# A change to a kernel

A Trainium2 kernel in Tile. Each change is traced through the code before it is run; then its result is given, and at the end why.

## The inputs

From the reference program:

~~~python
D_MODEL = 1024
BATCH = 1
SEQ = 512
DEPTH = 2
GRID_W = 64
N_HEADS = 16
HEAD_DIM = D_MODEL // N_HEADS
NA_ROWS = 8
NA_COLS = 16
NA_QCOLS = NA_COLS
NA_KCOLS = 2 * NA_COLS
GQA_KV_HEADS = 4
GQA_GROUP = N_HEADS // GQA_KV_HEADS
Q_BLOCK = 128
ROPE_THETA = 10000.0
ROPE_PAIRS = HEAD_DIM // 4
N_GROUPS = 4
EXPERTS_PER_GROUP = 8
N_EXPERTS = N_GROUPS * EXPERTS_PER_GROUP
TOP_K = 2
D_EXPERT = D_MODEL // 2
MOE_BLOCK = 128
N_MIXERS = 2
N_NA_LAYERS = (DEPTH + 1) // 2
N_GQA_LAYERS = DEPTH // 2
DEEPNORM_ALPHA = (2 * DEPTH) ** 0.25
DEEPNORM_BETA = (8 * DEPTH) ** -0.25
ADA_INIT = 0.2
LN_EPS = 1e-5
RMS_EPS = 1e-6
kernel_name = "hybrid_natten_gqa_hmoe_deepnorm"
_drawn_inputs = setup_inputs
def setup_inputs(seed: int = 0) -> dict:
    key = jax.random.key(seed)
    ks = jax.random.split(key, 20)
    f32 = jnp.float32
    D = D_MODEL
    inv = D ** -0.5
    kvd = GQA_KV_HEADS * HEAD_DIM
    def nrm(k, shape, scale):
        return jax.random.normal(k, shape, f32) * scale
    na_cols = jnp.concatenate([jnp.ones((2 * D,), f32), jnp.full((D,), DEEPNORM_BETA, f32)])
    gqa_cols = jnp.concatenate([jnp.ones((D + kvd,), f32), jnp.full((kvd,), DEEPNORM_BETA, f32)])
    return {
        "x": nrm(ks[0], (BATCH, SEQ, D), 1.0),
        "c": nrm(ks[1], (BATCH, D), 1.0),
        "ada_w": nrm(ks[2], (DEPTH, D, 6 * D), ADA_INIT * inv),
        "ada_b": nrm(ks[3], (DEPTH, 6 * D), 0.01),
        "ln_g": 1.0 + nrm(ks[4], (DEPTH, 2, D), 0.01),
        "ln_b": nrm(ks[5], (DEPTH, 2, D), 0.01),
        "na_w_qkv": nrm(ks[6], (N_NA_LAYERS, D, 3 * D), inv) * na_cols,
        "na_rpb": nrm(ks[7], (N_NA_LAYERS, N_HEADS, 2 * NA_ROWS - 1, 2 * NA_COLS - 1), 0.1),
        "na_w_o": nrm(ks[8], (N_NA_LAYERS, D, D), inv * DEEPNORM_BETA),
        "gqa_w_qkv": nrm(ks[9], (N_GQA_LAYERS, D, D + 2 * kvd), inv) * gqa_cols,
        "gqa_q_norm": 1.0 + nrm(ks[10], (N_GQA_LAYERS, HEAD_DIM), 0.01),
        "gqa_k_norm": 1.0 + nrm(ks[11], (N_GQA_LAYERS, HEAD_DIM), 0.01),
        "gqa_w_o": nrm(ks[12], (N_GQA_LAYERS, D, D), inv * DEEPNORM_BETA),
        "moe_w_group": nrm(ks[13], (DEPTH, D, N_GROUPS), inv),
        "moe_b_group": nrm(ks[14], (DEPTH, N_GROUPS), 0.01),
        "moe_w_expert": nrm(ks[15], (DEPTH, D, N_EXPERTS), inv),
        "moe_b_expert": nrm(ks[16], (DEPTH, N_EXPERTS), 0.01),
        "moe_w_gate": nrm(ks[17], (DEPTH, N_EXPERTS, D, D_EXPERT), inv),
        "moe_w_up": nrm(ks[18], (DEPTH, N_EXPERTS, D, D_EXPERT), inv),
        "moe_w_down": nrm(ks[19], (DEPTH, N_EXPERTS, D_EXPERT, D), (D_EXPERT ** -0.5) * DEEPNORM_BETA),
    }
def setup_inputs(seed=0):
    import zlib
    import numpy as np
    out = dict(_drawn_inputs(seed))
    spreads = {}
    factors = {'ada_b': 3.914,
     'na_rpb': 8.0,
     'gqa_q_norm': 26.347,
     'gqa_k_norm': 27.419,
     'moe_b_group': 6.971,
     'moe_b_expert': 6.032}
    for name, (base, spread) in spreads.items():
        noise = np.random.default_rng([zlib.crc32(name.encode()), seed]).standard_normal(out[name].shape)
        drawn = base * np.exp(spread * noise) if base else spread * noise
        out[name] = __import__('jax').numpy.asarray(drawn.astype(out[name].dtype))
    for name, factor in factors.items():
        out[name] = (out[name] * factor).astype(out[name].dtype)
    return out
~~~

## The kernel

This version passes the check below. Parts that the changes do not touch are left out, as marked.

~~~python
import numpy as np
from contextlib import ExitStack
import concourse.bass as bass
import concourse.tile as tile
from concourse import mybir
from concourse.bass import ds
F32 = mybir.dt.float32
F32R = mybir.dt.float32r
BF16 = mybir.dt.bfloat16
I32 = mybir.dt.int32
AF = mybir.ActivationFunctionType
OP = mybir.AluOpType
AX = mybir.AxisListType
PSUM = bass.MemoryType.PSUM
P = 128
D = 1024
S = 512
NT = S // P
KD = D // P
H = 16
HD = 64
E = 32
F = 512
CAP = 64
NITEM = 16
DEPTH = 2
ALPHA = (2 * DEPTH) ** 0.25
LN_EPS = 1e-5
# ... lines 29 to 37 left out
class Trunk:
    def __init__(self, ctx, tc, a, out, dbg=None):
# ... lines 40 to 43 left out
        take = lambda n: [rest.pop(0) for _ in range(n)]
# ... lines 45 to 54 left out
    def plan(self):
        a, wl = self.a, self.wl
        def add(key, ap, dst=None):
# ... lines 58 to 65 left out
        def xs(c0, c1):
            for t in range(NT):
                direct(("x", t, c0), a["x"][t][:, c0:c1], self.X[t][:, c0:c1])
# ... lines 69 to 72 left out
        for g in range(4):
            aq(g // 2, g % 2)
            aq(2 + g // 2, g % 2)
            if g == 0:
                for l in range(DEPTH):
# ... lines 78 to 96 left out
        for l in range(DEPTH):
# ... lines 98 to 120 left out
    def slots(self, l, pool):
        self.extra.append(pool)
        self.xend = self.wend[l]
        return len(self.extra)
    def close_x(self):
        assert all(n == 0 for _, n in self.wt.values())
# ... lines 127 to 153 left out
    def rstd(self, pool, v, n, eps, extra, tag, out=None):
        nc = self.nc
        t = pool.tile([P, n], F32, name=tag + "t", bufs=2)
        nc.vector.tensor_scalar(t, v, eps, None, op0=OP.add)
        r = pool.tile([P, n], F32, name=tag + "r", bufs=2)
        nc.scalar.activation(r, t, AF.Ln)
        nc.scalar.activation(r, r, AF.Exp, scale=-0.5)
        u = pool.tile([P, n], F32, name=tag + "u", bufs=2)
        if n == 1:
            nc.vector.scalar_tensor_tensor(u, r, t, r, op0=OP.mult, op1=OP.mult)
        else:
            nc.vector.tensor_tensor(u, r, r, op=OP.mult)
            nc.vector.tensor_tensor(u, u, t, op=OP.mult)
        nc.vector.tensor_scalar(u, u, -0.5 * extra, 1.5 * extra, op0=OP.mult, op1=OP.add)
        out = r if out is None else out
        nc.vector.tensor_tensor(out, r, u, op=OP.mult)
        return out
    def mm(self, out, l, r, start, stop, **kw):
        self.nc.tensor.matmul(out, l, r, start=start, stop=stop, **kw)
    def tr(self, out, in_):
        self.nc.tensor.transpose(out, in_, self.ident)
    def act_table(self, name):
        self.tc.keep_in_program_order(self.nc.scalar.preload_act_table_set(name))
    def split(self, pool, src, shape, bufs):
        nc = self.nc
        h = pool.tile(list(shape), F32R, name="wh", bufs=bufs)
        lo = pool.tile(list(shape), F32R, name="wl", bufs=bufs)
        nc.scalar.activation(h, src, AF.Copy)
        nc.gpsimd.tensor_tensor(lo, src, h.bitcast(F32), op=OP.subtract)
        return h, lo
    def run(self):
        tc, nc, ctx, a = self.tc, self.nc, self.ctx, self.a
        cst = ctx.enter_context(tc.tile_pool(name="cst", bufs=1))
        self.wpool = ctx.enter_context(tc.tile_pool(name="wp", bufs=NWB))
        ctx.enter_context(tc.manual_schedule(engines={mybir.EngineType.SP}))
        self.X = [cst.tile([P, D], F32, name=f"X{t}") for t in range(NT)]
        self.mod = [cst.tile([P, F], F32, name=f"mod{l}") for l in range(DEPTH)]
        self.col = [cst.tile([P, 4, KD], F32, name=f"col{l}") for l in range(DEPTH)]
        def const(name, *shape):
            return name, cst.tile([P, *shape], F32, name="c_" + name)
        self.early = [const("c", KD), const("ident", P), const("indc", NR)]
        self.late = [const("lnc", DEPTH, 4, KD), const("iota64", CAP), const("iom", E)]
        self.late += [const(f"rb{l}", 36) for l in range(DEPTH)] + [const(f"wr{l}", KD, 36) for l in range(DEPTH)]
        self.cT, self.ident, self.indc = (t for _, t in self.early)
        self.lnc, self.iota64, self.iom = (t for _, t in self.late[:3])
        self.rb, self.wr = [t for _, t in self.late[3:5]], [t for _, t in self.late[5:7]]
# ... lines 200 to 202 left out
        for l in range(DEPTH):
# ... lines 204 to 220 left out
    def row(self, ps, l, j):
        self.mm(ps, bcast(self.indc[:, j:j + 1], [P, P]), self.mod[l], True, True)
    def dve_ada(self, pool, pp, l, j, n=3):
        nc = self.nc
        acc = pool.tile([P, F], F32, name="dacc", bufs=n)
        for h in range(2):
            w = self.W(("ada", l, j, h)).rearrange("p (k n) -> p k n", k=4)
            for k in range(4):
                s = self.csil[:, 4 * h + k:4 * h + k + 1]
                if h == 0 and k == 0:
                    nc.vector.tensor_scalar(acc, w[:, k, :], s, None, op0=OP.mult)
                else:
                    nc.vector.scalar_tensor_tensor(acc, w[:, k, :], s, acc, op0=OP.mult, op1=OP.add)
        self.accs.append((j, acc))
# ... lines 235 to 237 left out
    def flush(self, pp):
        n, l = 32 * len(self.accs), self.accl
        if n:
            ps = pp.tile([P, F], F32, name="pt")
            for i, (j, acc) in enumerate(self.accs):
                self.mm(ps[32 * i:32 * i + 32], self.Zo[:, 32 - j:64 - j], acc, True, True, tile_position=(0, 32 * i))
# ... lines 244 to 250 left out
    def transp(self, k, pp, tag):
        ps = pp.tile([P, S], F32, name=tag, **({"bufs": 2} if tag == "pt" else {}))
        for t in range(NT):
            self.tr(ps[:, 128 * t:128 * t + 128], self.X[t][:, 128 * k:128 * k + 128])
        return ps
    def put_hT(self, k, ps, hH, hL, sc, sh, pool, act):
        nc = self.nc
        nc.scalar.activation(hH[:, k, :], ps, AF.Identity, scale=sc[:, k:k + 1], bias=sh[:, k:k + 1])
        f = pool.tile([P, S], F32, name="hf", bufs=2)
        if act:
            nc.scalar.activation(f, ps, AF.Identity, scale=sc[:, k:k + 1], bias=sh[:, k:k + 1])
        else:
            nc.vector.tensor_scalar(f, ps, sc[:, k:k + 1], sh[:, k:k + 1], op0=OP.mult, op1=OP.add)
        nc.vector.tensor_tensor(hL[:, k, :], f, hH[:, k, :].bitcast(F32), op=OP.subtract)
    def mixer0(self, oT, right):
# ... lines 266 to 269 left out
        with tc.tile_pool(reuse_waits="tile", name="v0", bufs=1) as vp:
            V = vp.tile([P, NT, D], F32, name="V")
            V6 = vp.tile([P, NT - 1, D], F32, name="V6")
            ht = tc.tile_pool(reuse_waits="tile", name="ht0", bufs=1, side="right")
            hp = ht.__enter__()
            hH = hp.tile([P, KD, S], F32R, name="hTH")
            hL = hp.tile([P, KD, S], F32R, name="hTL")
            with tc.tile_pool(reuse_waits="tile", name="m0", bufs=1) as pool, tc.tile_pool(reuse_waits="tile", name="m0p", bufs=1, space=PSUM) as pp:
                self.values(pool, pp, ad, hH, hL, V, V6)
            with tc.tile_pool(reuse_waits="tile", name="n0", bufs=1) as pool, tc.tile_pool(reuse_waits="tile", name="n0p", bufs=2, space=PSUM) as pp:
                def done():
                    self.flush(pp)
                    ht.__exit__(None, None, None)
                    ads.close()
                self.neighbours(pool, pp, ad, hH, hL, V, V6, oT, done)
                w = self.split_wo(0, right("wh", 4))
                self.ada_cols(pp, self.mod[0], self.col[0], ((2, 8, 1.0), (3, 6, 0.0)), "pt")
# ... lines 287 to 293 stand in the diff
        for z, x in zip(hk, w):
            wH[z] = pool.tile([P, 2048], F32R, name=f"w{self.nh}")
            wL[z] = self.W(("wl", l, *z), True)
            self.free.append(0)
            for k in range(4):
                c = slice(512 * k, 512 * k + 512)
                nc.scalar.activation(wH[z][:, c], x[:, c], AF.Copy)
                eng = nc.gpsimd if l or k % 2 else nc.vector
                eng.tensor_tensor(wL[z][:, c], x[:, c], wH[z][:, c].bitcast(F32), op=OP.subtract)
        return wH, wL
    def values(self, pool, pp, ad, hH, hL, V, V6):
        nc = self.nc
        Z = pool.tile([P, KD, 36], F32, name="Z")
# ... lines 307 to 310 left out
        for l in range(DEPTH):
# ... lines 312 to 314 left out
        nc.scalar.activation(csil, self.cT, AF.Exp, scale=-1.0)
# ... lines 316 to 321 left out
        def first(g):
# ... lines 323 to 325 left out
            for j in (j0, 2 + j0):
# ... lines 327 to 332 left out
                if j == j0:
                    for k in (2 * g, 2 * g + 1):
                        xT[k] = pool.tile([P, S], F32, name="xT", bufs=4)
                        px = self.transp(k, pp, "tx")
                        if k % 2:
                            nc.scalar.activation(xT[k], px, AF.Copy)
# ... lines 339 to 346 left out
            k2 = slice(2 * g, 2 * g + 2)
# ... lines 348 to 351 left out
        def project(acc, wh, wl, k, c):
            for t in range(NT):
                ts = slice(128 * t, 128 * t + 128)
                self.mm(acc[t], hH[:, k, ts], wh[:, c], k == 0, False)
                self.mm(acc[t], hH[:, k, ts], wl[:, c], False, False)
                self.mm(acc[t], hL[:, k, ts], wh[:, c], False, k == KD - 1)
# ... lines 358 to 365 left out
        for h in range(2):
            acc = [pp.tile([P, S], F32, name="pj", bufs=4) for _ in range(NT)]
            for g in range(4):
                if h == 0 and 0 < g < 3:
                    first(g + 1)
                (wh, wl), whl = whl, halves(h + g // 3, (g + 1) % 4) if h + g < 4 else None
                for k in range(2):
                    project(acc, wh, wl, 2 * g + k, slice(512 * k, 512 * k + 512))
            if h == 0:
                self.late_consts()
            c = slice(512 * h, 512 * h + 512)
            for t in range(NT):
                nc.vector.tensor_copy(V[:, t, c], acc[t])
                if t < NT - 1:
                    nc.scalar.activation(V6[0:64, t, c], acc[t][64:128], AF.Copy)
                if t:
                    nc.scalar.activation(V6[64:128, t - 1, c], acc[t][0:64], AF.Copy)
        for z in self.vada[0] + self.vada[1]:
            self.dve_ada(ad, pp, *z)
    def neighbours(self, pool, pp, ad, hH, hL, V, V6, oT, done):
        nc, a = self.nc, self.a
        wqk = {}
        def project(i):
            qk = []
            for n in range(2):
                if i % 2 == 0:
                    wqk[n] = self.W(("qk", n, i // 2)).rearrange("p (k n) -> p k n", k=KD)
                wh, wl = self.split(pool, wqk[n][:, :, 128 * (i % 2):128 * (i % 2) + 128], [P, 1024], 3)
                wh, wl = (z.rearrange("p (k n) -> p k n", k=KD) for z in (wh, wl))
                ps = pp.tile([P, S], F32, name="pj")
                for k in range(KD):
                    self.mm(ps, wh[:, k], hH[:, k, :], k == 0, False)
                    self.mm(ps, wh[:, k], hL[:, k, :], False, False)
# ... lines 399 to 402 left out
                else:
                    nc.scalar.activation(qk[n], ps, AF.Copy)
            return qk
        def attention(i, q, k):
            bias = {}
            po = pp.tile([P, 4, P], F32, name="po", bufs=1)
            rz = pool.tile([P, 4, 2], F32, name="rz", bufs=2)
            for b in range(4):
                k0, ty = (0, 64, 192, 256)[b], (0, 1, 1, 2)[b]
                if ty not in bias:
                    bias[ty] = pool.tile([P, 2, 256], F32, name="bias", bufs=4)
                    nc.scalar.dma_start(bias[ty], a["nab"][i, ty])
                pr = pool.tile([P, 2, 256], F32, name="pr", bufs=3)
                s = pool.tile([P, 1, 2], F32, name="st", bufs=6)
                pss = [pp.tile([P, 256], F32, name="ps", bufs=3) for _ in range(2)]
                for h in range(2):
                    r = slice(64 * h, 64 * h + 64)
                    self.mm(pss[h], q[r, 128 * b:128 * b + 128], k[r, k0:k0 + 256], True, True)
                for h in range(2):
                    nc.vector.tensor_tensor_reduce(out=pr[:, h, :], in0=pss[h], in1=bias[ty][:, h, :], scale=-1.0,
                                                   scalar=3.0e38, op0=OP.add, op1=OP.min, accum_out=s[:, 0, h:h + 1])
                for h in range(2):
                    nc.scalar.activation(pr[:, h, :], pr[:, h, :], AF.Exp, bias=s[:, 0, h:h + 1], scale=-1.0,
# ... lines 426 to 431 left out
                nc.scalar.activation(t, pt, AF.Copy)
                for kt in range(2):
                    for h in range(2):
                        hs = slice(128 * i + 64 * h, 128 * i + 64 * h + 64)
# ... lines 436 to 449 left out
    def mixer1(self, st):
# ... lines 451 to 455 left out
        with tc.tile_pool(reuse_waits="tile", name="m1", bufs=1) as pool, tc.tile_pool(reuse_waits="tile", name="m1p", bufs=2, space=PSUM) as pp:
            rt = pool.tile([P, 4, NT, HD], F32, name="rt")
# ... lines 458 to 469 left out
            acc = [pp.tile([P, 4, HD], F32, name="pj", bufs=4) for t in range(NT)]
            for k in range(KD):
                self.put_hT(k, self.transp(k, pp, "pt"), hH, hL, c1[:, 0], c1[:, 1], pool, True)
                wh, wl = whl[k // 4]
                c = slice(256 * (k % 4), 256 * (k % 4) + 256)
                for t in range(NT):
                    ts = slice(128 * t, 128 * t + 128)
                    po = acc[t].rearrange("p h d -> p (h d)")
                    self.mm(po, hH[:, k, ts], wh[:, c], k == 0, False)
                    self.mm(po, hH[:, k, ts], wl[:, c], False, False)
                    self.mm(po, hL[:, k, ts], wh[:, c], False, k == KD - 1)
            def proj(key):
                w = self.W(key)
                hl = [self.split(pool, w[:, 1024 * x:1024 * x + 1024], [P, 1024], 4) for x in range(2)]
                for t in range(NT):
                    ts = slice(128 * t, 128 * t + 128)
                    ps = pp.tile([P, 4, HD], F32, name="pj", bufs=4)
                    po = ps.rearrange("p h d -> p (h d)")
                    for k in range(KD):
                        c = slice(256 * (k % 4), 256 * (k % 4) + 256)
                        wh, wl = hl[k // 4]
                        self.mm(po, hH[:, k, ts], wh[:, c], k == 0, False)
                        self.mm(po, hH[:, k, ts], wl[:, c], False, False)
                        self.mm(po, hL[:, k, ts], wh[:, c], False, k == KD - 1)
                    yield t, ps
            def rope(ps, t, which, ss):
                sq = pool.tile([P, 4, HD], F32, name="sq", bufs=1)
                nc.scalar.activation(sq, ps, AF.Square)
                nc.vector.tensor_reduce(ss[:, t, :], sq, axis=AX.X, op=OP.add)
# ... lines 499 to 508 left out
            def root(ss, extra, n, tag):
                v = pool.tile([P, n * 4], F32, name="v" + tag, bufs=2)
                nc.vector.tensor_scalar(v, ss, 1.0 / HD, None, op0=OP.mult)
                return self.rstd(pool, v, n * 4, RMS_EPS, extra, tag).rearrange("p (a b) -> p a b", a=n)
            ss = pool.tile([P, NT, 4], F32, name="ss", bufs=2)
            kk = {}
            for t, ps in enumerate(acc):
# ... lines 516 to 518 left out
            r = root(ss.rearrange("p a b -> p (a b)"), 1.0, NT, "rs")
            for t in range(NT):
                nc.vector.tensor_tensor(kk[t], kk[t], bcast(r[:, t, :, None], [P, 4, HD]), op=OP.mult)
                kd = pool.tile([P, 2, 4, 2, HD], F32R, name="kd", bufs=1)
                for d in range(2):
                    nc.scalar.activation(kd[:, 0, :, d, :], kk[t], AF.Copy)
                nc.vector.tensor_tensor(kd[:, 1, :, 0, :], kk[t], kd[:, 0, :, 0, :].bitcast(F32), op=OP.subtract)
                nc.gpsimd.tensor_tensor(kd[:, 1, :, 1, :], kk[t], kd[:, 0, :, 1, :].bitcast(F32), op=OP.subtract)
                for n in range(2):
# ... lines 528 to 532 left out
                    else:
                        nc.scalar.activation(kHL[n][:, :, 128 * t:128 * t + 128], pt, AF.Copy)
            for t, ps in proj(("kv", 1)):
                nc.scalar.activation(V[:, t, :], ps, AF.Copy)
            for c in range(4):
                h = c // 2
                if c % 2 == 0:
                    pg = pp.tile([P, F], F32, name="pg", bufs=1)
                    self.row(pg, 0, 16 + h)
                    pb = pp.tile([P, F], F32, name="pb", bufs=1)
                    self.row(pb, 0, 18 + h)
                for t in range(2 * (c % 2), 2 * (c % 2) + 2):
                    x = self.X[t][:, 512 * h:512 * h + 512]
# ... lines 546 to 553 left out
                if c < 3:
                    r = root(ss.rearrange("p a b -> p (a b)"), HD ** -0.5, NT, "rs")
                for t in range(NT):
# ... lines 557 to 559 left out
                    nc.scalar.activation(qd[:, :, 0, :], qq[t], AF.Copy)
                    nc.vector.tensor_tensor(qd[:, :, 1, :], qq[t], qd[:, :, 0, :].bitcast(F32), op=OP.subtract)
# ... lines 562 to 564 left out
                    nc.scalar.activation(qS[c][:, t], pt, AF.Copy)
        def attention(t, pool, pp, oT):
            for i in range(2):
                PT = []
                rz = pool.tile([P, 4, 2], F32, name="rz", bufs=3)
                for x in range(2):
# ... lines 571 to 573 left out
                    for j in range(4):
                        ps = pp.tile([P, S], F32, name="ps", bufs=3)
# ... lines 576 to 578 left out
                        nc.vector.tensor_reduce(s[:, 0:1], ps, axis=AX.X, op=OP.max, negate=True)
                        pr = pool.tile([P, S], F32, name="pr", bufs=4)
                        nc.scalar.activation(pr, ps, AF.Exp, bias=s[:, 0:1], accum_out=rz[:, j, x:x + 1])
# ... lines 582 to 586 left out
                        else:
                            nc.scalar.activation(pT[:, :, j, :], pt, AF.Copy)
# ... lines 589 to 595 left out
                nc.scalar.activation(oH, o, AF.Copy)
                nc.gpsimd.tensor_tensor(oL, o, oH.bitcast(F32), op=OP.subtract)
        return attention
    def scaled(self, pool, pp, dst, po, rz):
# ... lines 600 to 607 left out
        nc.scalar.activation(r, pt, AF.Copy)
# ... lines 609 to 611 left out
    def layer(self, l):
        nc, a, tc, X = self.nc, self.a, self.tc, self.X
        st = ExitStack()
        with ExitStack() as xs:
            rs = ExitStack()
            def right(n, bufs=1, stack=xs):
                return stack.enter_context(tc.tile_pool(reuse_waits="tile", name=f"{n}{l}", bufs=bufs, side="right"))
            if l:
                attention = self.mixer1(st)
                wh = right("wh", 4)
            else:
                ot = right("ot", 2)
                no = self.slots(l, ot)
                oT = [ot.tile([P, 2048], F32, name=f"w{no}").rearrange("p (k n) -> p k n", k=4) for _ in range(2)]
                w = self.mixer0(oT, right)
            wk = right("wk", 1, rs)
            pp = rs.enter_context(tc.tile_pool(reuse_waits="tile", name=f"wkp{l}", bufs=2, space=PSUM))
            at = st.enter_context(tc.tile_pool(reuse_waits="tile", name=f"at{l}", bufs=1)) if l else None
            g1 = wk.tile([P, D], F32, name="g1")
            for h in range(2):
                ps = pp.tile([P, F], F32, name="pw")
                self.row(ps, l, 4 + h)
# ... lines 634 to 647 left out
            nc.scalar.activation(cs, ps, AF.Copy)
            lg = wk.tile([P, NT, 36], F32, name="lg")
            def project(t, lg, oH, oL):
                y = wk.tile([P, D], F32, name="hx", bufs=1)
                for h in range(2):
                    pw = pp.tile([P, F], F32, name="pw")
                    for k in range(KD):
                        wh, wl = (z[h, k // 4][:, 512 * (k % 4):512 * (k % 4) + 512] for z in w)
                        self.mm(pw, oH[:, k, :], wh, k == 0, False)
                        self.mm(pw, oH[:, k, :], wl, False, False)
                        self.mm(pw, oL[:, k, :], wh, False, k == KD - 1)
                    c = slice(512 * h, 512 * h + 512)
                    x = X[t][:, c]
                    nc.vector.tensor_tensor(y[:, c], pw, g1[:, c], op=OP.mult)
                    nc.vector.scalar_tensor_tensor(x, x, ALPHA, y[:, c], op0=OP.mult, op1=OP.add)
                hx = wk.tile([P, KD, P], F32, name="hx", bufs=1)
                for g in range(2):
                    pt = pp.tile([P, 4, P], F32, name="pt")
                    for k in range(4):
                        self.tr(pt[:, k, :], X[t][:, 512 * g + 128 * k:512 * g + 128 * k + 128])
                    nc.scalar.activation(hx[:, 4 * g:4 * g + 4, :], pt, AF.Copy)
                pl = pp.tile([P, 36], F32, name="pt")
                for k in range(KD):
                    self.mm(pl, hx[:, k, :], wr[:, k, :], k == 0, k == KD - 1)
                mv = wk.tile([P, 2], F32, name="mv", bufs=2)
                self.stats(wk, X[t], mv)
                nm = wk.tile([P, 1], F32, name="nm", bufs=2)
                nc.vector.tensor_scalar(nm, mv[:, 0:1], -1.0, None, op0=OP.mult)
                r = self.rstd(wk, mv[:, 1:2], 1, LN_EPS, 1.0, "ln")
                nc.vector.scalar_tensor_tensor(lg, cs, nm, pl, op0=OP.mult, op1=OP.add)
                nc.vector.scalar_tensor_tensor(lg, lg, r, rb, op0=OP.mult, op1=OP.add)
                nc.vector.tensor_scalar(X[t], X[t], mv[:, 0:1], r, op0=OP.subtract, op1=OP.mult)
            oTs = []
            ys = ExitStack()
            def open_wy():
                wy = ys.enter_context(tc.tile_pool(reuse_waits="tile", name=f"wy{l}", bufs=NWY[l]))
                self.free = [self.slots(l, wy)] * NWY[l] + self.free
            if l == 0:
                open_wy()
            for t in range(NT):
                oTs.append([wk.tile([P, KD, P], F32R, name=n, bufs=b) for n, b in (("oH", 2), ("oL", 1 + l))])
                if l:
                    attention(t, at, pp, oTs[t])
                    if t == 0:
                        w = self.split_wo(l, wh)
                else:
                    for g in range(2):
                        oH, oL = (z[:, 4 * g:4 * g + 4] for z in oTs[t])
                        o = oT[g][:, :, 128 * t:128 * t + 128]
                        nc.scalar.activation(oH, o, AF.Copy)
                        nc.vector.tensor_tensor(oL, o, oH.bitcast(F32), op=OP.subtract)
# ... lines 699 to 705 left out
                            self.dve_ada(wk, pp, *z)
            if l == 0:
                self.ada_cols(pp, self.mod[1], self.col[1], ((0, 2, 1.0), (1, 0, 0.0), (2, 8, 1.0), (3, 6, 0.0)), "pt")
            else:
                st.close()
                open_wy()
            with ys, tc.tile_pool(reuse_waits="tile", name=f"hp{l}", bufs=1) as hp:
                self.free += [self.nh, 0] * 4
                zH = [hp.tile([P, D], F32R, name=f"zH{t}") for t in range(NT)]
                zL = [hp.tile([P, D], F32R, name=f"zL{t}") for t in range(NT)]
                G2 = hp.tile([P, D], F32, name="G2")
                rt = {"pos": hp.tile([P, NT, E], F32, name="pos"), "gate": hp.tile([P, NT, E], F32, name="gate"),
                      "cnt": hp.tile([P, E], F32, name="cnt"), "nb": hp.tile([P, E], F32, name="nb"),
                      "tot": hp.tile([P, 1], I32, name="tot"), "A2": hp.tile([P, 2, KD], F32, name="A2x"),
# ... lines 720 to 727 stand in the diff
                    if t < NT - 1:
                        self.router(t, wk, pp, "pt", lg[:, t, :], rt)
                    nc.scalar.activation(zH[t], X[t], AF.Copy)
                    nc.vector.tensor_tensor(zL[t], X[t], zH[t].bitcast(F32), op=OP.subtract)
                rs.close()
                self.moe(l, zH, zL, G2, rt, lg3)
                self.close_x()
    def stats(self, pool, z, mv):
        nc = self.nc
        bs = pool.tile([P, 2, 6], F32, name="bs", bufs=2)
# ... lines 738 to 747 stand in the diff
        def tl(s):
            n[0] += s
            return tmp[:, n[0] - s:n[0]]
        g4, iom4 = lg[:, 0:4], self.iom[:, 0:4]
        TS, STT = nc.vector.tensor_scalar, nc.vector.scalar_tensor_tensor
        def first(x, iom, m, w):
            o = tl(w)
            nc.vector.tensor_reduce(m, x, axis=AX.X, op=OP.max)
            STT(o, x, m, iom, op0=OP.is_equal, op1=OP.mult)
            ix = tl(1)
            nc.vector.tensor_reduce(ix, o, axis=AX.X, op=OP.min)
            return o, ix
        gm, m1, m2 = tl(1), tl(1), tl(1)
        og, ix = first(g4, iom4, gm, 4)
# ... lines 762 to 779 left out
        nc.scalar.activation(eg, g4, AF.Exp, bias=ng, accum_out=zg)
        TS(n1, m1, -1.0, None, op0=OP.mult)
        nc.scalar.activation(e1, m2, AF.Exp, bias=n1)
# ... lines 783 to 786 left out
        STT(rt["gate"][:, t, :], M1, gb, M0, op0=OP.mult, op1=OP.add)
    def counts(self, pool, pp, rt):
        nc = self.nc
        pr = pp.tile([P, E], F32, name="tp", bufs=2)
        for s in range(NT):
            self.mm(pr, self.ones, rt["M"][:, s, :], s == 0, s == NT - 1)
        nc.vector.tensor_copy(rt["cnt"], pr)
        tmp = pool.tile([P, F], F32, name="h", bufs=1)
        nb = tmp[:, 0:7 * E].rearrange("p (e b) -> p e b", b=7)
        for b in range(1, 8):
            nc.vector.tensor_scalar(nb[:, :, b - 1], rt["cnt"], float(CAP * b), None, op0=OP.is_gt)
        nc.vector.tensor_reduce(rt["nb"], nb, axis=AX.X, op=OP.add)
        tot = tmp[:, 8 * E:8 * E + 1]
# ... lines 800 to 806 stand in the diff
            sh = pool.tile([P, 2, 64], F32, name="sh")
            nc.vector.memset(sh, 0.0)
            nc.vector.tensor_copy(sh[:, 0, 32:64], rt["nb"])
            for i, d in enumerate((1, 2, 4, 8, 16)):
                nc.vector.tensor_tensor(sh[:, (i + 1) % 2, 32:64], sh[:, i % 2, 32:64],
                                        sh[:, i % 2, 32 - d:64 - d], op=OP.add)
            nc.vector.tensor_tensor(off, sh[:, 1, 32:64], rt["nb"], op=OP.subtract)
            io, ic = self.iota64, self.iom
            nc.vector.tensor_scalar(off, off, 100.0, None, op0=OP.subtract)
            c1, c2, df = (pool.tile([P, NITEM, E], F32, name=f"c{i}") for i in range(3))
            nc.vector.tensor_tensor(df, bcast(ic[:, 0:NITEM, None], [P, NITEM, E]),
                                    bcast(off[:, None, :], [P, NITEM, E]), op=OP.subtract)
            nc.vector.tensor_scalar(c1, df, 0.0, None, op0=OP.is_ge)
            nc.vector.tensor_tensor(c2, df, bcast(rt["nb"][:, None, :], [P, NITEM, E]), op=OP.is_lt)
# ... lines 821 to 824 left out
            nc.vector.tensor_reduce(sub, df, axis=AX.X, op=OP.add)
            nc.vector.tensor_tensor(c2, c1, bcast(ic[:, None, :], [P, NITEM, E]), op=OP.mult)
            ef = pool.tile([P, NITEM], F32, name="ef")
            nc.vector.tensor_reduce(ef, c2, axis=AX.X, op=OP.add)
            ei = pool.tile([P, NITEM], I32, name="ei")
            nc.vector.tensor_scalar(ei, ef, 100.0, None, op0=OP.add)
            with tc.For_i(0, rv, 1) as it:
# ... lines 832 to 841 left out
                nc.vector.tensor_reduce(pe, tm, axis=AX.X, op=OP.add)
                nc.vector.tensor_scalar(pe, pe, so, None, op0=OP.subtract)
                nc.vector.tensor_tensor(tm, rt["gate"], csb, op=OP.mult)
                nc.vector.tensor_reduce(ge, tm, axis=AX.X, op=OP.add)
# ... lines 846 to 849 left out
                pg = pp.tile([P, KD, CAP], F32, name="gc")
# ... lines 851 to 859 left out
                for n in range(2):
                    gu[n] = pp.tile([CAP, F], F32, name=f"gu{n}")
                    for kh in range(2):
                        w = pool.tile([P, 4, F], F32, name="ow")
# ... lines 864 to 866 left out
                h = pool.tile([CAP, F], F32, name="h")
                nc.scalar.activation(h, gu[0], AF.Silu)
                nc.vector.tensor_tensor(h, h, gu[1], op=OP.mult)
                ph = pp.tile([P, 4, CAP], F32, name="tp")
                for f in range(4):
                    nc.tensor.transpose(ph[:, f, :], h[:, 128 * f:128 * f + 128], self.ident[0:CAP, 0:CAP])
                hT = pool.tile([P, 4, CAP], F32, name="hx")
                nc.vector.tensor_copy(hT, ph)
                pd = pp.tile([CAP, 2, F], F32, name="pd")
                for fh in range(2):
                    w = pool.tile([P, 2, D], F32, name="ow")
                    nc.sync.dma_start(w, a["dn"][l, ds(es, 1), fh].rearrange("a p (k n) -> (a p) k n", k=2))
                    for f in range(2):
                        for x in range(2):
                            self.mm(pd[:, x, :], hT[:, 2 * fh + f, :], w[:, f, 512 * x:512 * x + 512],
                                    fh == 0 and f == 0, fh == 1 and f == 1)
                psl = pp.tile([CAP, 4], F32, name="tp")
# ... lines 884 to 887 left out
                y = pool.tile([CAP, D], F32, name="y")
                nc.vector.scalar_tensor_tensor(y, pd.rearrange("p a n -> p (a n)"), gs, G2[0:CAP],
                                               op0=OP.mult, op1=OP.mult)
                pt = pp.tile([CAP, NT, P], F32, name="tp")
                for t in range(NT):
                    self.tr(pt[:, t, :], oh[:, t, :].bitcast(F32))
                ot = pool.tile([CAP, NT, P], F32, name="OTo")
                nc.vector.tensor_copy(ot, pt)
                for t in range(NT):
                    for x in range(2):
                        pc = pp.tile([P, F], F32, name="gc")
                        self.mm(pc, ot[:, t, :], y[:, 512 * x:512 * x + 512], True, True)
                        xs = X[t][:, 512 * x:512 * x + 512]
                        nc.vector.tensor_tensor(xs, xs, pc, op=OP.add)
            tick = pool.tile([P, 1], F32, name="tick")
            nc.scalar.activation(tick, X[0][:, 0:1], AF.Copy)
# ... lines 904 to 910 stand in the diff
        with tc.tile_pool(reuse_waits="tile", name=f"mo{l}", bufs=2) as pool, tc.tile_pool(reuse_waits="tile", name=f"mop{l}", bufs=1, space=PSUM) as pp:
            OH, xT, OT, GS, YH, YL = {}, {}, {}, {}, {}, {}
            def onehot(q):
                OH[q] = pool.tile([P, NT, 4, CAP], F32R, name="OH", bufs=1)
                return mark(q, 0, NT) if q else None
            def mark(q, t0, t1):
                n, r = t1 - t0, slice(t0, t1)
                nc.vector.tensor_tensor(OH[q][:, r], bcast(self.iota64[:, None, None, :], [P, n, 4, CAP]),
                                        bcast(rt["pos"][:, r, 4 * q:4 * q + 4, None], [P, n, 4, CAP]), op=OP.is_equal)
            def begin():
                onehot(0)
# ... lines 922 to 929 stand in the diff
                                k % 2 == 0 and t == 0 and x == 0, k % 2 == 1 and t == NT - 1 and x == 1)
                mark(0, 0, NT - 1)
                self.router(NT - 1, pool, pp, "tp", lg3, rt)
                for k in range(KD):
                    for t in range(NT - 1):
                        add(k, t)
                mark(0, NT - 1, NT)
                for k in range(KD):
                    add(k, NT - 1)
                    if k % 2:
                        scaled(0, k - 1, ps[k - 1])
                        scaled(0, k, ps[k])
            def scaled(q, k, ps):
# ... lines 943 to 945 left out
                else:
                    nc.scalar.activation(xT[q][:, k, :], ps, AF.Identity, scale=s, bias=b)
            def gather(q):
                xT[q] = pool.tile([P, KD, 256], F32, name="xT", bufs=1)
                oh = OH[q].rearrange("p t e s -> p t (e s)")
                for kk in range(KD // 2):
                    ps = pp.tile([P, 2, 256], F32, name="gc", bufs=2)
# ... lines 953 to 960 left out
            def slots(q):
                oh = OH[q].rearrange("p t e s -> p t (e s)").bitcast(F32)
                for i in range(2):
                    j = 2 * q + i
                    pt = pp.tile([P, NT, P], F32, name="tp", bufs=2)
                    for t in range(NT):
                        self.tr(pt[:, t, :], oh[:, t, 128 * i:128 * i + 128])
                    OT[j] = pool.tile([P, NT, P], F32R, name="OT", bufs=3)
                    nc.scalar.activation(OT[j], pt, AF.Copy)
                    pg = pp.tile([P, 2], F32, name="tp", bufs=2)
                    for t in range(NT):
                        self.mm(pg, oh[:, t, 128 * i:128 * i + 128], rt["gate"][:, t, 2 * j:2 * j + 2], t == 0, t == NT - 1)
                    GS[j] = pool.tile([P, 1], F32, name="GS", bufs=4)
                    for x in range(2):
                        nc.vector.tensor_copy(GS[j][64 * x:64 * x + 64], pg[64 * x:64 * x + 64, x:x + 1])
            def combine(j, ts, hs=range(2)):
                for t in ts:
                    for h in hs:
                        ps = pp.tile([P, F], F32, name="gc", bufs=2)
                        for n, y in ((0, YH), (1, YL)):
                            self.mm(ps, OT[j][:, t, :], y[j][:, 512 * h:512 * h + 512], n == 0, n == 1)
                        x = X[t][:, 512 * h:512 * h + 512]
                        nc.vector.tensor_tensor(x, x, ps, op=OP.add)
            def residual():
                for h in range(2):
                    pg = pp.tile([P, F], F32, name="tp", bufs=2)
                    self.row(pg, l, 12 + h)
                    pb = pp.tile([P, F], F32, name="tp", bufs=2)
                    self.row(pb, l, 14 + h)
                    for t in range(NT):
                        x = X[t][:, 512 * h:512 * h + 512]
                        nc.vector.scalar_tensor_tensor(x, x, ALPHA, pg, op0=OP.mult, op1=OP.mult)
                        nc.vector.scalar_tensor_tensor(x, pb, ALPHA, x, op0=OP.mult, op1=OP.add)
            def expert_pair(j, fill, mid):
                q, o = j // 2, 128 * (j % 2)
                gu = []
                for n in range(2):
                    g = pp.tile([P, F], F32, name=f"gu{n}")
# ... lines 999 to 1001 left out
                        for k in range(4):
                            kk = 4 * kh + k
                            for i in range(2):
                                self.mm(g[64 * i:64 * i + 64], xT[q][:, kk, o + 64 * i:o + 64 * i + 64], w[i][:, k, :],
                                        kk == 0, kk == KD - 1)
                            if n and kk % 2 and fill:
                                fill.pop(0)()
                h = pool.tile([P, F], F32, name="h", bufs=1)
                nc.scalar.activation(h, gu[0], AF.Silu)
                nc.vector.tensor_tensor(h, h, gu[1], op=OP.mult)
                mid()
                pt = pp.tile([P, 4, P], F32, name="tp", bufs=2)
                for f in range(4):
# ... lines 1015 to 1038 stand in the diff
                ps = pp.tile([P, F], F32, name="tp", bufs=2)
                self.row(ps, l, 10 + h)
                nc.vector.tensor_scalar(G2[:, 512 * h:512 * h + 512], ps, 1.0, None, op0=OP.add)
            self.counts(pool, pp, rt)
# ... lines 1043 to 1086 stand in the diff
def _layout(i):
    f = np.float32
    o = {}
    g = lambda n: np.asarray(i[n])
    c_ = np.ascontiguousarray
    perm = (np.arange(S) % 8) * 64 + np.arange(S) // 8
    o["x"] = c_(g("x")[0][perm].reshape(NT, P, D))
    o["c"] = c_(g("c")[0].reshape(KD, P).T)
    aw = g("ada_w").reshape(DEPTH, 2, 4, P, 12, F)
    o["ada"] = c_(aw.transpose(0, 4, 1, 3, 2, 5)).reshape(DEPTH, 12, 2, P, 4 * F)
    ln = np.stack([g("ln_g")[:, 0], g("ln_b")[:, 0], g("ln_g")[:, 1], g("ln_b")[:, 1]], 1)
    o["adaq"] = c_(g("ada_w")[0, :, :4 * F].reshape(KD, P, 4, 2, 256).transpose(2, 3, 1, 0, 4)).reshape(4, 2, P, 2048)
    o["adab"] = c_(np.concatenate([g("ada_b").reshape(DEPTH, 12, F), ln.reshape(DEPTH, 8, F)], 1))
    o["lnc"] = c_(ln.reshape(DEPTH, 4, KD, P).transpose(3, 0, 1, 2))
    w0 = g("na_w_qkv")[0]
    o["wqk"] = c_(w0[:, :2 * D].reshape(KD, P, 2, 4, 256).transpose(2, 3, 1, 0, 4)).reshape(2, 4, P, 2048)
    o["wv"] = c_(w0[:, 2 * D:].reshape(2, 4, P, 2, F).transpose(3, 0, 2, 1, 4)).reshape(2, 2, P, 2048)
    r0 = np.arange(D)
# ... lines 1105 to 1107 left out
    o["wo"] = c_(wo.reshape(2, 2, 4, P, 2, F).transpose(0, 4, 1, 3, 2, 5)).reshape(2, 2, 2, P, 2048)
    w1 = g("gqa_w_qkv")[0]
    o["wq1"] = c_(w1[:, :D].reshape(KD, P, 4, 256).transpose(2, 1, 0, 3)).reshape(4, P, 2048)
    o["wkv1"] = c_(w1[:, D:].reshape(KD, P, 2, 256).transpose(2, 1, 0, 3)).reshape(2, P, 2048)
# ... lines 1112 to 1114 left out
    for l in range(DEPTH):
# ... lines 1116 to 1118 left out
    gu = np.stack([g("moe_w_gate"), g("moe_w_up")], 2).reshape(DEPTH, E, 2, 2, 4, P, F)
    o["gu"] = c_(gu.transpose(0, 1, 2, 3, 5, 4, 6)).reshape(DEPTH, E, 2, 2, P, 4 * F)
    dn = g("moe_w_down").reshape(DEPTH, E, 2, 2, P, D)
    o["dn"] = c_(dn.transpose(0, 1, 2, 4, 3, 5)).reshape(DEPTH, E, 2, P, 2 * D)
# ... lines 1123 to 1135 left out
    o["ident"] = np.eye(P, dtype=f)
# ... lines 1137 to 1148 left out
def kernel(**inputs):
# ... lines 1150 to 1156 left out
    out = nc.dram_tensor("out_0", (NT, P, D), F32, kind="ExternalOutput").ap()
# ... lines 1158 to 1160 left out
    got = np.asarray(r.results[0]["out_0"]).reshape(S, D)
    perm = (np.arange(S) % 8) * 64 + np.arange(S) // 8
    res = np.empty((1, S, D), np.float32)
    res[0, perm] = got
    return res
~~~

## The check

Each version is built for the chip and then run in the instruction-level simulator with its race detector on. The run must end, and the outputs must be finite and agree with the reference within bounds. A version can fail by a data race, a semaphore race, a deadlock, NaN or inf, wrong values, a read of memory that it has not written, or a refusal by the build. The simulator fills memory that was never written with NaN and refuses most reads of bytes that still belong to an earlier tile. Tile gives a tile its slot at its first write; tiles of one tag take their slots in the order in which the code first writes them, while other ready work may be reordered; a deadlock over slots is found when the kernel is built.

## Change 1, to the kernel above

~~~diff
--- before.py
+++ after.py
@@ -287,7 +287,7 @@
         return w
     def split_wo(self, l, pool):
         nc = self.nc
-        self.nh = self.slots(l, pool)
+        self.nh, self.wh = self.slots(l, pool), pool
         hk = [(h, kh) for h in range(2) for kh in range(2)]
         w = [self.W(("wo", l, *z), True) for z in hk]
         wH, wL = {}, {}
@@ -720,8 +720,6 @@
                       "mv": hp.tile([P, NT, 2], F32, name="mvx"), "rs": hp.tile([P, 2, NT], F32, name="rsx"), "M": hp.tile([P, NT, E], BF16, name="Mb")}
                 lg3 = hp.tile([P, 36], F32, name="lg3")
                 nc.vector.tensor_copy(rt["A2"], A2)
-                if l == DEPTH - 1:
-                    rt["out"] = hp.tile([P, 2, D], F32, name="rows")
                 for t in range(NT):
                     if t == 0:
                         project(NT - 1, lg3, *oTs[NT - 1])
@@ -738,10 +736,10 @@
         for h in range(2):
             nc.vector.bn_stats(bs[:, h, :], z[:, 512 * h:512 * h + 512])
         nc.vector.bn_aggr(mv, bs.rearrange("p a b -> p (a b)"))
-    def scales(self, pool, rt):
-        r, mv = rt["rs"], rt["mv"]
-        self.rstd(pool, mv[:, :, 1], NT, LN_EPS, 1.0, "ln", out=r[:, 0, :])
-        self.nc.vector.scalar_tensor_tensor(r[:, 1, :], mv[:, :, 0], -1.0, r[:, 0, :], op0=OP.mult, op1=OP.mult)
+    def scales(self, pool, rt, t):
+        r, mv = rt["rs"], rt["mv"][:, t, :]
+        self.rstd(pool, mv[:, 1:2], 1, LN_EPS, 1.0, "ln", out=r[:, 0, t:t + 1])
+        self.nc.vector.scalar_tensor_tensor(r[:, 1, t:t + 1], mv[:, 0:1], -1.0, r[:, 0, t:t + 1], op0=OP.mult, op1=OP.mult)
     def router(self, t, pool, pp, tag, lg, rt):
         nc = self.nc
         tmp, n = pool.tile([P, F], F32, name="h", bufs=1 + (tag == "pt")), [0]
@@ -800,7 +798,7 @@
         nc.vector.tensor_reduce(tot, rt["nb"], axis=AX.X, op=OP.add)
         nc.vector.tensor_copy(rt["tot"], tot)
     def overflow(self, l, zH, zL, G2, rt):
-        nc, a, X, tc = self.nc, self.a, self.X, self.tc
+        nc, a, X, tc = self.nc, self.a, rt["XR"], self.tc
         rv = nc.values_load(rt["tot"][0:1, 0:1], min_val=0, max_val=NITEM)
         with tc.If(rv > 0), tc.tile_pool(reuse_waits="tile", name=f"ov{l}", bufs=1) as pool, tc.tile_pool(reuse_waits="tile", name=f"ovp{l}", bufs=1, space=PSUM) as pp:
             off = pool.tile([P, E], F32, name="off")
@@ -904,7 +902,8 @@
             self.act_table("natural_log_exp_and_others")
             for t in range(NT):
                 self.stats(pool, X[t], rt["mv"][:, t, :])
-            self.scales(pool, rt)
+                self.scales(pool, rt, t)
+                self.finish(l, t, [X[t][:, 512 * h:512 * h + 512] for h in range(2)], rt)
     def moe(self, l, zH, zL, G2, rt, lg3):
         nc, a, X, tc = self.nc, self.a, self.X, self.tc
         NQ = E // 4
@@ -922,8 +921,8 @@
                 xT[0] = pool.tile([P, KD, 256], F32, name="xT", bufs=1)
                 oh = OH[0].rearrange("p t e s -> p t (e s)")
                 ps = [pp.tile([P, 2, 256], F32, name="gc", bufs=2) for _ in range(2)]
-                pd = pp.tile([P, 2, F], F32, name="pd").rearrange("p a (b s) -> p a b s", b=2)
-                ps = [ps[k // 2][:, k % 2, :] for k in range(4)] + [pd[:, k // 2, k % 2, :] for k in range(4)]
+                ps += [pp.tile([P, 2, 256], F32, name=f"pd{x}") for x in range(2)]
+                ps = [ps[k // 2][:, k % 2, :] for k in range(KD)]
                 def add(k, t):
                     for x, hh in ((0, zH), (1, zL)):
                         self.mm(ps[k], hh[t][:, 128 * k:128 * k + 128], oh[:, t, :],
@@ -1015,24 +1014,39 @@
                     self.tr(pt[:, f, :], h[:, 128 * f:128 * f + 128])
                 hx = pool.tile([P, 4, P], F32, name="hx", bufs=1)
                 nc.scalar.activation(hx, pt, AF.Copy)
-                pd = pp.tile([P, 2, F], F32, name="pd")
+                pd = [pp.tile([P, F], F32, name=f"pd{x}") for x in range(2)]
                 w = {(fh, i): self.W(("dn", l, 2 * j + i, fh)).rearrange("p (k n) -> p k n", k=2)
                      for fh in range(2) for i in range(2)}
                 order = [(f, x) for f in range(4) for x in range(2)]
                 if j == 2 * NQ - 1:
-                    order = [(f, x) for x in range(2) for f in range(4)]
+                    order = order[:4] + [(f, x) for x in range(2) for f in range(2, 4)]
+                    seed(range(6))
                 for f, x in order:
                     for i in range(2):
-                        self.mm(pd[64 * i:64 * i + 64, x, :], hx[:, f, 64 * i:64 * i + 64],
+                        self.mm(pd[x][64 * i:64 * i + 64], hx[:, f, 64 * i:64 * i + 64],
                                 w[f // 2, i][:, f % 2, 512 * x:512 * x + 512], f == 0, f == 3)
                 YH[j] = pool.tile([P, D], F32R, name="YH", bufs=1)
                 YL[j] = pool.tile([P, D], F32R, name="YL", bufs=1)
                 for x in range(2):
                     c = slice(512 * x, 512 * x + 512)
                     y = pool.tile([P, F], F32, name="y", bufs=1)
-                    nc.vector.scalar_tensor_tensor(y, pd[:, x, :], GS[j], G2[:, c], op0=OP.mult, op1=OP.mult)
+                    nc.vector.scalar_tensor_tensor(y, pd[x], GS[j], G2[:, c], op0=OP.mult, op1=OP.mult)
                     nc.scalar.activation(YH[j][:, c], y, AF.Copy)
                     nc.vector.tensor_tensor(YL[j][:, c], y, YH[j][:, c].bitcast(F32), op=OP.subtract)
+            acc, units = {}, [(h, t) for h in range(2) for t in range(NT)]
+            def seed(ns):
+                for n in ns:
+                    h, t = units[n]
+                    tag = ("gc", "gc", "gu0", "gu1", "tp", "tp", "pd0", "pd1")[n]
+                    acc[h, t] = pp.tile([P, F], F32, name=tag, bufs=2 if n in (0, 1, 4, 5) else 1)
+                    self.mm(acc[h, t], self.ident, X[t][:, 512 * h:512 * h + 512], True, False)
+            def rows():
+                rt["out"] = self.wh.tile([P, 2048], F32, name=f"w{self.nh}").rearrange("p (n d) -> p n d", n=2)
+                for n in range(2):
+                    for h in range(2):
+                        ps = pp.tile([P, F], F32, name="tp", bufs=2)
+                        self.row(ps, l, 16 + 2 * n + h)
+                        nc.scalar.activation(rt["out"][:, n, 512 * h:512 * h + 512], ps, AF.Copy)
             begin()
             slots(0)
             for h in range(2):
@@ -1043,44 +1057,51 @@
             residual()
             self.act_table("silu_and_others")
             for j in range(2 * NQ):
+                if j == 2 * NQ - 1:
+                    XR = [self.wh.tile([P, 2048], F32, name=f"w{self.nh}") for _ in range(2)]
+                    rt["XR"] = [XR[t // 2][:, D * (t % 2):D * (t % 2) + D] for t in range(NT)]
                 fill = [lambda t=t, h=h: combine(j - 1, (t,), (h,)) for t in range(NT) for h in range(2)] if j else []
                 def mid():
                     for f in fill:
                         f()
+                    if j == 2 * NQ - 1 and l == DEPTH - 1:
+                        rows()
                     if j % 2 == 0 and j // 2 + 1 < NQ:
                         onehot(j // 2 + 1)
                     if j % 2 and j // 2 + 1 < NQ:
                         gather(j // 2 + 1)
                         slots(j // 2 + 1)
                 expert_pair(j, fill, mid)
-            if l == DEPTH - 1:
-                for n in range(2):
-                    for h in range(2):
-                        ps = pp.tile([P, F], F32, name="tp", bufs=2)
-                        self.row(ps, l, 16 + 2 * n + h)
-                        nc.scalar.activation(rt["out"][:, n, 512 * h:512 * h + 512], ps, AF.Copy)
             self.act_table("natural_log_exp_and_others")
-            combine(2 * NQ - 1, range(NT), (0,))
+            j = 2 * NQ - 1
+            seed(range(6, 8))
+            bs = pool.tile([P, NT, 2, 6], F32, name="bs", bufs=1)
+            for h, t in units:
+                c = slice(512 * h, 512 * h + 512)
+                for n, y in ((0, YH), (1, YL)):
+                    self.mm(acc[h, t], OT[j][:, t, :], y[j][:, c], False, n == 1)
+                nc.vector.bn_stats(bs[:, t, h, :], acc[h, t])
+                nc.scalar.activation(rt["XR"][t][:, c], acc[h, t], AF.Copy)
+                if h:
+                    nc.vector.bn_aggr(rt["mv"][:, t, :], bs[:, t].rearrange("p a b -> p (a b)"))
+                    self.scales(pool, rt, t)
             for t in range(NT):
-                combine(2 * NQ - 1, (t,), (1,))
-                self.stats(pool, X[t], rt["mv"][:, t, :])
-            self.scales(pool, rt)
+                self.finish(l, t, [acc[h, t] for h in range(2)], rt)
         self.overflow(l, zH, zL, G2, rt)
-        last = l == DEPTH - 1
-        if True:
-            for t in range(NT):
-                r, mu, nm = rt["rs"][:, 0, t:t + 1], rt["mv"][:, t, 0:1], rt["rs"][:, 1, t:t + 1]
-                for h in range(2):
-                    c = slice(512 * h, 512 * h + 512)
-                    x = X[t][:, c]
-                    if last or t % 2:
-                        nc.scalar.activation(x, x, AF.Identity, scale=r, bias=nm)
-                    else:
-                        nc.vector.tensor_scalar(x, x, mu, r, op0=OP.subtract, op1=OP.mult)
-                    if last:
-                        nc.vector.tensor_tensor(x, x, rt["out"][:, 0, c], op=OP.mult)
-                        (nc.gpsimd if t < 2 else nc.vector).tensor_tensor(x, x, rt["out"][:, 1, c], op=OP.add)
-                        nc.sync.dma_start(self.out[t, :, c], x)
+    def finish(self, l, t, src, rt):
+        nc, last = self.nc, l == DEPTH - 1
+        r, mu, nm = rt["rs"][:, 0, t:t + 1], rt["mv"][:, t, 0:1], rt["rs"][:, 1, t:t + 1]
+        for h in range(2):
+            c = slice(512 * h, 512 * h + 512)
+            x = self.X[t][:, c]
+            if last or h == 0:
+                nc.scalar.activation(x, src[h], AF.Identity, scale=r, bias=nm)
+            else:
+                nc.vector.tensor_scalar(x, src[h], mu, r, op0=OP.subtract, op1=OP.mult)
+            if last:
+                nc.vector.tensor_tensor(x, x, rt["out"][:, 0, c], op=OP.mult)
+                (nc.gpsimd if t < 2 else nc.vector).tensor_tensor(x, x, rt["out"][:, 1, c], op=OP.add)
+                nc.sync.dma_start(self.out[t, :, c], x)
 def trunk(tc, aps, out, dbg=None):
     with ExitStack() as ctx:
         Trunk(ctx, tc, aps, out, dbg).run()
~~~

### Trace

1. Hunks in order.
- `split_wo`: keeps the pool as `self.wh`.
- `layer`: the `hp` tile `rows` for `rt["out"]` is removed.
- `scales`: now per token tile, `rstd` with n = 1, writes `rs[:, 0/1, t]`.
- `overflow`: its `X` becomes `rt["XR"]`.
- End of `overflow`: calls `scales` and `finish` per t inside the `If`, with `src` from XR.
- `begin`: the two-bank tag `pd` becomes tags `pd0`, `pd1` of `[P, 2, 256]`.
- `expert_pair`: `pd` is two `[P, F]` tiles; a new order for j = 15; `seed(range(6))` is called.
- New `seed`: eight PSUM accumulators on tags gc, gc, gu0, gu1, tp, tp, pd0, pd1, started by an identity matmul of X.
- New `rows`: `rt["out"]` from `self.wh`, tag `w{nh}`.
- Loop: two XR tiles from `self.wh`; `rows()` in `mid` at j = 15 of the last layer.
- Tail: last combine into `acc`, `bn_stats` on PSUM, ScalarE copy to XR, `finish` from PSUM.
- `finish`: normalisation from `src` into `self.X`, with the output DMA in the last layer.

2. PSUM space in `mop`. Tags: gc 2 banks, tp 2, gu0 1, gu1 1, pd0 1, pd1 1, total 8. Before, `pd` was `[P, 2, F]` fp32, 4 KiB, two banks, so the total was also 8. Each new tile is at most 2 KiB: one bank. The `bufs` in `seed` match the earlier uses: 2 for gc and tp, the pool default 1 for gu and pd. It fits exactly.

3. `begin`. `ps[k // 2][:, k % 2, :]` gives k = 0..3 the two gc tiles, k = 4, 5 pd0, k = 6, 7 pd1. Start is set at `k % 2 == 0 and t == 0 and x == 0`. The Trainium skill, PSUM — Partial Sum Buffer, states that a first matmul clears the written-bits of the whole bank and a later matmul without the flag overwrites where the bit is clear. So k = 4, t = 0 clears pd0, and k = 5 overwrites columns 256..511, then adds. Each pair owns one bank, so no second start lands in an open group.

4. Down projection order at j = 15. `order[:4]` is (0,0), (0,1), (1,0), (1,1), then (2,0), (3,0), (2,1), (3,1). Each `pd[x]` half sees f = 0 with start first and f = 3 last. Halves i = 0, 1 are partitions 0..63 and 64..127, different quadrants. All four f are summed for both x.

5. Can `seed` wait for a slot whose release needs a later instruction? At j = 15, `fill` holds eight combines of pair 14; four are popped in the n = 1 loop (kk = 1, 3, 5, 7), the other four run in `mid`. All are written before `seed`, and their gc tiles are released by the VectorE add. gu0 and gu1 are released by the Silu and the multiply. The tp slots hold `pt` (released by the `hx` copy) and, in layer 1, the last `ps` of `rows` (released by its copy). `gather` is skipped, since 15 // 2 + 1 = 8 is not below NQ = 8. From `seed` to the end of the pool, the printed code allocates no further gc, gu or tp tile. `seed(range(6, 8))` needs pd0 and pd1, released by `scalar_tensor_tensor(y, pd[x], ...)`, which waits only on the down matmuls and the `y` slot. No cycle forms.

6. Values in `acc`. Units are n = 0..3 for h = 0, n = 4..7 for h = 1. Each seed reads X after `residual` and the combines of pairs 0..14, which Tile orders as read after write. `ident.T @ X` gives X, with start set. Then `OT[15][:, t]` times YH and YL add with start False. Each acc has its own bank, so no other start clears its bits. The sum equals the old `x + ps`. `tr` already uses `self.ident` in fp32, and `row` already issues fp32 matmuls of 512 columns, so the operand types are legal.

7. PSUM readers. `bn_stats`, the ScalarE copy and `finish` all read one bank from two engines. The same PSUM page warns that ScalarE and VectorE reads of one bank and quadrant collide. Tile serialises two engines on the same bank of a tile. Each instruction has one PSUM tensor input and writes SBUF. GpSimd in `finish` touches only `x` and `rt["out"]`, both SBUF. The scalars `mu`, `r` are fp32 in SBUF.

8. Statistics. At h = 1, t = 0, `bn_aggr` reads `bs[:, 0]`: half 0 was written at unit 0, half 1 just before. The same holds for t = 3 at units 3 and 7. `rstd` with n = 1 uses tags lnt, lnr, lnu with two slots, each released in the same call. `finish` for t reads `rs[:, 0, t]`, `rs[:, 1, t]` and `mv[:, t, 0]`, all written by then. `x*r + (-mu*r)` equals `(x - mu)*r`. The table with Ln and Exp is loaded before; Copy and Identity need no switch.

9. Lifetime of `self.wh`. The pool comes from `right("wh", 4)` with stack `xs`, in both layers. `rs.close()` closes only `wk` and `wkp`; `xs` stays open through `moe`, `overflow` and `close_x`. The new tiles are `[P, 2048]` fp32, 8 KiB per partition, the size of the `wH` tiles of the same tag. SBUF does not grow; it shrinks by the 8 KiB of `rows`.

10. Slots of tag `w{nh}`: four. `self.free += [self.nh, 0] * 4` lends them to the weight stream; the body of `W` is left out. Layer 0 adds two tiles, layer 1 three. Are they first written in an order that blocks? `rows` is written in `mid` at j = 15. At most the four `dn` tiles of pair 15 remain unconsumed then, and the printed list alternates this tag with pool 0. A block would need all four slots held by those `dn` tiles, whose matmuls come after `rows`. XR0 is first written at unit 0 and XR1 at unit 2, after all weights of the layer are consumed, so rows, XR0 and XR1 take three of four slots. `self.xend = self.wend[l]` names a layer bound for these pools. The printed lines show no shortage.

11. `close_x` asserts on `self.wt`; XR and `rows` are taken by `pool.tile`, not `W`, so they add no printed entry.

12. Overflow. XR holds un-normalised rows: t = 0 at XR0[:, 0:1024], t = 3 at XR1[:, 1024:2048], both halves written at the eight units before the `If`. The loop adds to XR, recomputes `mv` and `rs`, and `finish` rewrites `self.X` from XR, not from the normalised X. With a mean load of 1024 / 32 = 32 against CAP = 64, the branch may run. In layer 1 `self.out[t, :, c]` is then written twice. The Trainium skill, DMA: Bandwidth & Descriptors, states that one queue does not order two DMAs. Here the second `finish` overwrites `x`, which the first DMA reads, so it waits for that DMA's completion; the second DMA reads the new `x`. The writes are ordered by that chain.

13. Weighing. No fault follows from the printed lines. The riskiest new access is the second store to `self.out`, closed by the `activation(x, src[h], ...)` that must wait on the first store. Next is slot pressure on `w{nh}` at `rows`, then PSUM at exactly eight banks. The version is expected to pass.

Verdict before the run: it passes the check (chance of passing: 72 in 100).

### Result

The version passed the check.

## Why change 1 passed

A near version deadlocked:

~~~text
DeadlockException: Deadlock detected!
Tile tp_12261 (needed by I-12262, InstMatmult from kernel.py::172) is waiting for a slot of tag 'tp' (without tag= or offset=, a tile's tag is its name) of pool 'mop1' (bufs=2); all of that tag's slots are held by tp_12230, tp_12232.
If the tiles on a line above must be live at the same time, raise bufs= for their tag or give some of them another tag.
  line 1177, in kernel: with _tile.TileContext(nc) as tc:
~~~

From that version to this one:

~~~diff
--- before.py
+++ after.py
@@ -1041,4 +1041,11 @@
                     acc[h, t] = pp.tile([P, F], F32, name=tag, bufs=2 if n in (0, 1, 4, 5) else 1)
                     self.mm(acc[h, t], self.ident, X[t][:, 512 * h:512 * h + 512], True, False)
+            def rows():
+                rt["out"] = self.wh.tile([P, 2048], F32, name=f"w{self.nh}").rearrange("p (n d) -> p n d", n=2)
+                for n in range(2):
+                    for h in range(2):
+                        ps = pp.tile([P, F], F32, name="tp", bufs=2)
+                        self.row(ps, l, 16 + 2 * n + h)
+                        nc.scalar.activation(rt["out"][:, n, 512 * h:512 * h + 512], ps, AF.Copy)
             begin()
             slots(0)
@@ -1058,4 +1065,6 @@
                     for f in fill:
                         f()
+                    if j == 2 * NQ - 1 and l == DEPTH - 1:
+                        rows()
                     if j % 2 == 0 and j // 2 + 1 < NQ:
                         onehot(j // 2 + 1)
@@ -1064,11 +1073,4 @@
                         slots(j // 2 + 1)
                 expert_pair(j, fill, mid)
-            if l == DEPTH - 1:
-                rt["out"] = self.wh.tile([P, 2048], F32, name=f"w{self.nh}").rearrange("p (n d) -> p n d", n=2)
-                for n in range(2):
-                    for h in range(2):
-                        ps = pp.tile([P, F], F32, name="tp", bufs=2)
-                        self.row(ps, l, 16 + 2 * n + h)
-                        nc.scalar.activation(rt["out"][:, n, 512 * h:512 * h + 512], ps, AF.Copy)
             self.act_table("natural_log_exp_and_others")
             j = 2 * NQ - 1
~~~

The tightest resource is tag `tp` of the `mop` pool, which has two slots. In the last pair (j = 2 * NQ - 1 = 15), `seed(range(6))` gives units 4 and 5 the tag "tp". These are `acc[1, 0]` and `acc[1, 1]`, and they stay live until `finish` reads them. Any later `tp` tile must wait for that.

The near version ran the `rt["out"]` block after the loop, under `if l == DEPTH - 1:`. Its `ps = pp.tile([P, F], F32, name="tp", bufs=2)` came after the seeds, so its `self.row` matmul needed a third slot. That `ps` feeds the first write of `rt["out"]`. The XR tiles share its tag `w{nh}` and the code writes them later, so their first writes wait for it. The copies into `rt["XR"]` read the accumulators, so the two `tp` slots cannot be released. The message matches: `tp_12261` waits in pool 'mop1' while `tp_12230` and `tp_12232` hold both slots; the last two `tp` tiles that the code writes before that block are those two accumulators. The kernel before the change had the block in the same place, but no long-lived `tp` tile existed there.

The line that keeps it right is `if j == 2 * NQ - 1 and l == DEPTH - 1: rows()` inside `mid`. `mid()` runs before `pt` and before `seed`, so all four `ps` tiles are released by their copies first. The rule comes from the message and the code: live tiles of a tag may not exceed `bufs`. A chip run: not run.

The trace in hindsight. Step 5 decided it: no gc, gu or tp tile is allocated after `seed`, and `rows` runs earlier, in `mid`. Its detail holds: at `seed` the tp slots hold "`pt` ... and, in layer 1, the last `ps` of `rows`". That is right for layer 1, as `pt` follows the fourth `ps`. Step 9 is false in a small point: `rows` existed only in the last layer, so layer 0 saves nothing, and tag `bs` of the `mo` pool grows from two tiles of 48 bytes to one of 192 bytes per partition. Step 13 did not name the `tp` order among its risks, though it was the line a near version broke. Steps 10 and 11 rested on the left-out body of `W`; the clean build settles that `w{nh}` does not run short. Step 12 guessed that the overflow branch may run; the pass does not show whether it did, so the double store stays open.

To carry over. When a change parks long-lived PSUM accumulators on a tag that short-lived tiles also use, list every later `tile()` of that tag up to the accumulators' last reader and count the live tiles against `bufs`.
